# A change to a kernel

A Trainium2 kernel in Tile. Each change is traced through the code before it is run; then its result is given, and at the end why.

## The inputs

From the reference program:

~~~python
D_MODEL = 2048
BATCH = 1
SEQ = 256
DEPTH = 2
N_MIXERS = 2
N_ATTN = (DEPTH + 1) // 2
N_HGRN = DEPTH // 2
ATTN_HEAD_DIM = 64
ATTN_HEADS = D_MODEL // ATTN_HEAD_DIM
ATTN_KV_HEADS = ATTN_HEADS // 8
ATTN_GROUP = ATTN_HEADS // ATTN_KV_HEADS
WINDOW = 128
BLOCK = 128
ATTN_Q_DIM = ATTN_HEADS * ATTN_HEAD_DIM
ATTN_KV_DIM = ATTN_KV_HEADS * ATTN_HEAD_DIM
ATTN_IN_DIM = ATTN_Q_DIM + 2 * ATTN_KV_DIM
ATTN_SCALE = 1.0 / math.sqrt(ATTN_HEAD_DIM)
HGRN_EXPAND = 128
HGRN_HEADS = D_MODEL // HGRN_EXPAND
HGRN_DK = HGRN_EXPAND
HGRN_DV = D_MODEL // HGRN_HEADS
HGRN_FDIM = HGRN_HEADS * HGRN_DK
HGRN_IDIM = HGRN_HEADS * HGRN_DV
HGRN_IN_DIM = 2 * HGRN_FDIM + 2 * HGRN_IDIM
HGRN_SCALE = 1.0 / math.sqrt(HGRN_DK)
CHUNK = 64
D_FF = 4 * D_MODEL
N_MOD = 6
EPS = 1e-6
kernel_name = "hybrid_swa_hgrn2_block"
_first_inputs = setup_inputs
_narrow_inputs = setup_inputs
~~~

The reference program's inputs, by name, type and shape:

~~~text
x: float32 [1, 256, 2048]
c: float32 [1, 2048]
mod_w: float32 [2, 2048, 12288]
mod_b: float32 [2, 12288]
norm_mix: float32 [2, 2048]
norm_mlp: float32 [2, 2048]
attn_w_in: float32 [1, 2048, 2560]
attn_w_out: float32 [1, 2048, 2048]
attn_q_gain: float32 [1, 64]
attn_k_gain: float32 [1, 64]
attn_sinks: float32 [1, 32]
hgrn_w_in: float32 [1, 2048, 8192]
hgrn_w_out: float32 [1, 2048, 2048]
hgrn_o_gain: float32 [1, 16, 128]
hgrn_lb_logits: float32 [2, 2048]
mlp_w1: float32 [2, 2048, 8192]
mlp_w2: float32 [2, 8192, 2048]
~~~

## The kernel

This version passes the check below. Parts that the changes do not touch are left out, as marked.

~~~python
from contextlib import ExitStack
import concourse.bass as bass
import concourse.tile as tile
from concourse import mybir
from concourse._compat import with_exitstack
F32 = mybir.dt.float32
F32R = mybir.dt.float32r
I32 = mybir.dt.int32
AF = mybir.ActivationFunctionType
ALU = mybir.AluOpType
AX = mybir.AxisListType
P = 128
T = 256
D = 2048
KB = 16
F = 8192
NCHUNK = F // D
EPS = 1e-6
HEADS = 32
HD = 64
NQ = 16
HG = 16
NRAW = 5
LAG = 2
GA = 12
DT = 3
DV = 1
UN = 3
NB = 4
NW = 5
@with_exitstack
def trunk(ctx, tc, a, out):
    nc = tc.nc
    pe, dve, act, sp, pool_q = nc.tensor, nc.vector, nc.scalar, nc.sync, nc.gpsimd
    const = ctx.enter_context(tc.tile_pool(name="const", bufs=1))
    wpool = ctx.enter_context(tc.tile_pool(name="wpool", bufs=NW))
    xpool = ctx.enter_context(tc.tile_pool(name="xpool", bufs=1))
    tmp = ctx.enter_context(tc.tile_pool(name="tmp", bufs=2))
    psum = ctx.enter_context(tc.tile_pool(name="psum", bufs=1, space=bass.MemoryType.PSUM))
    cst = const.tile([P, 547], F32, tag="cst", name="cst")
    sp.dma_start(out=cst, in_=a["cst"])
    cond = const.tile([P, D], F32, tag="cond", name="cond")
    xt = [xpool.tile([P, 4, T], F32, tag=f"x{k}", name=f"x{k}") for k in range(4)]
    X = [xt[k // 4][:, k % 4, :] for k in range(KB)]
    ccol, ident, sel = cst[:, 0:16], cst[:, 16:144], cst[:, 144:176]
    kq, ogain, sink2 = cst[:, 176:178], cst[:, 178:194], cst[:, 194:258]
    lbl = cst[:, 258:290].rearrange("p (a b) -> p a b", a=2)
# ... lines 48 to 50 left out
    ones = const.tile([P, P], F32, tag="ones", name="ones")
    dve.memset(ones, 1.0)
    epsc = const.tile([P, 1], F32, tag="epsc", name="epsc")
    dve.memset(epsc, EPS)
    mods = const.tile([P, 2, 96], F32, tag="mods", name="mods")
    cth = const.tile([P, KB], F32, tag="cth", name="cth")
# ... lines 57 to 59 left out
    for i in range(4):
        cd = tmp.tile([P, 4, P], F32, tag="w", name="cd", bufs=3)
        for j in range(4):
            dve.tensor_scalar(out=cd[:, j, :], in0=ident, scalar1=ccol[:, 4 * i + j:4 * i + j + 1],
                              scalar2=None, op0=ALU.mult)
        cb = psum.tile([P, 2 * T], F32, tag="mm", name="cb", bufs=3)
        pe.matmul(cb, lhsT=ones, rhs=cd, start=True, stop=True)
        act.copy(out=cond[:, i * 2 * T:(i + 1) * 2 * T], in_=cb)
    lb = const.tile([P, HG], F32, tag="lb", name="lb")
    om = const.tile([P, HG], F32, tag="om", name="om")
# ... lines 70 to 81 left out
    def rsqrt(v, y, t, b):
        dve.tensor_scalar(out=y.bitcast(I32), in0=v.bitcast(I32), scalar1=-0.5,
                          scalar2=float(0x5F3759DF), op0=ALU.mult, op1=ALU.add)
        dve.tensor_scalar(out=b, in0=v, scalar1=-0.5, scalar2=None, op0=ALU.mult)
        for _ in range(3):
            dve.tensor_tensor(out=t, in0=y, in1=y, op=ALU.mult)
            dve.tensor_tensor(out=t, in0=t, in1=b, op=ALU.mult)
            dve.scalar_tensor_tensor(out=y, in0=t, scalar=1.5, in1=y, op0=ALU.add, op1=ALU.mult)
    seq = []
    wpos = []
    def put(items, mod_items=(), per=None):
        mod_items = list(mod_items)
        n = len(items)
        done = 0
        for i, it in enumerate(items):
            want = -(-len(mod_items) * (i + 1) // n) if per is None else min(len(mod_items), per(i))
            while done < want:
                seq.append(mod_items[done])
                done += 1
            wpos.append(len(seq))
            seq.append(("w", len(wpos) - 1, it))
        seq.extend(mod_items[done:])
    def mods_of(l, which, k0=0, n=KB):
        return [("m", l, which * 16 + j) for j in range(k0, k0 + n)]
    def two(l, w1, w2, k0, n):
        return [e for p in zip(mods_of(l, w1, k0, n), mods_of(l, w2, k0, n)) for e in p]
    def gsets(sets_, base):
        return [("g", l, w * 16 + k, q, a["mod_g"][base + s, q])
                for s, (l, w, k) in enumerate(sets_) for q in range(4)]
    SH1, SC1, G1, SH2, SC2, G2 = range(6)
    KH = KB // 2
    seq += two(0, SC1, SH1, 0, KH)
    put([a["ain"][0, i] for i in range(10)], two(0, SC1, SH1, KH, KH), per=lambda i: (3 * i) // 2)
    put([a["ain"][1, i] for i in range(10)],
        gsets([(0, G1, 4 * s) for s in range(4)], 0), per=lambda i: 4 * ((i + 1) // 2) if i < 9 else 16)
    put([a["aout"][n] for n in range(16)],
        gsets([(0, w, k) for k in (0, 4) for w in (SC2, SH2)], 4) + two(0, SC2, SH2, KH, KH),
        per=lambda i: GA if i < 2 else GA + (i - 1) * (32 - GA) // 14)
    put([a["m1h"][0, i] for i in range(8)])
    put([a["m1h"][1, i] for i in range(8)])
    rest = []
    for c in range(NCHUNK):
        if c > 0:
            rest += [a["mlp1a"][(c - 1) * 16 + n] for n in range(16)]
        rest += [a["mlp2"][0, n * NCHUNK + c] for n in range(16)]
    put(rest, mods_of(0, G2) + two(1, SC1, SH1, 0, KB) + mods_of(1, G1))
    put([a["hin"][i] for i in range(64)], (two(1, SC2, SH2, 0, KB))[:26])
    put([a["hout"][n] for n in range(16)], (two(1, SC2, SH2, 0, KB))[26:], per=lambda i: i + 1)
    rest = []
    for c in range(NCHUNK):
        rest += [a["mlp1b"][c * 16 + n] for n in range(16)]
        rest += [a["mlp2"][1, n * NCHUNK + c] for n in range(16)]
    put(rest, mods_of(1, G2), per=lambda i: i // 4 + 1)
    raws = {}
    st = {"load": 0, "prep": 0, "w": 0}
    W = {}
    ready = set()
    def load_to(p):
        while st["load"] <= p and st["load"] < len(seq):
            e = seq[st["load"]]
            r = wpool.tile([P, D], F32, tag="raw", name="raw", bufs=NRAW)
            sp.dma_start(out=r, in_=a["mod_w"][e[1], e[2]] if e[0] == "m" else e[-1])
            raws[st["load"]] = r
            st["load"] += 1
    load_to(1)
    for k in range(4):
        sp.dma_start(out=xt[k], in_=a["x"][k])
    def prep_one():
        p = st["prep"]
# ... lines 151 to 159 left out
        else:
            W[e[1]] = []
            for i in range(2):
                part = r[:, i * (D // 2):(i + 1) * (D // 2)]
                wh = wpool.tile([P, D // 2], F32R, tag="wh", name="wh")
                wl = wpool.tile([P, D // 2], F32R, tag="wl", name="wl")
                act.copy(out=wh, in_=part)
                dve.tensor_tensor(out=wl, in0=part, in1=wh.bitcast(F32), op=ALU.subtract)
                W[e[1]].append((wh, wl))
        st["prep"] += 1
        if e[0] == "m":
            ready.add(e[1:])
        load_to(p + NRAW)
    def gemv(l, col, q, r):
# ... lines 174 to 179 left out
        if q == 3:
            row = wt(2 * T)
            act.copy(out=row, in_=gv)
            def fin():
                tp = psum.tile([P, 4, P], F32, tag="sm", name="gt", bufs=1)
                for j in range(4):
                    pe.transpose(tp[:, j, :], row[:, j * P:(j + 1) * P], ident)
                dve.tensor_reduce(out=mods[:, l, col:col + 4],
                                  in_=tp.rearrange("p j (g c) -> p j g c", c=32)[:, :, :, 0],
                                  axis=AX.X, op=ALU.add)
                ready.update((l, col + j) for j in range(4))
            fin()
    def prep_mods(l, which, upto=KB):
        while any((l, which * 16 + k) not in ready for k in range(upto)):
            if any(e[0] == "m" and e[1:] == (l, which * 16 + k) or e[0] == "g" and e[1] == l
                   and 0 <= which * 16 + k - e[2] < 4
                   for k in range(upto) for e in seq[st["prep"]:]):
                prep_one()
            else:
                hook()
    class Feed:
        def __init__(self, l, half, rbs):
            self.a, self.k, self.H = (l, half, rbs), 0, []
        def poll(self, upto=KB):
            l, half, rbs = self.a
            while self.k < upto and all((l, w * 16 + self.k + j) in ready for j in range(2)
                                        for w in ((SH1, SC1) if half == 0 else (SH2, SC2))):
                mod_prep(l, half, self.k, 2)
                for j in range(2):
                    self.H.append(make_h(l, half, rbs, self.k + j, 0))
                self.k += 2
        def need(self, upto):
            while self.k < upto:
                l, half, _ = self.a
                sh, sc = (SH1, SC1) if half == 0 else (SH2, SC2)
                prep_mods(l, sh, self.k + 2)
                prep_mods(l, sc, self.k + 2)
                self.poll(upto)
    def ahead(extra):
        w = min(st["w"] + extra, len(wpos) - 1)
        while st["prep"] <= wpos[w]:
            prep_one()
    bg = []
    bgst = {"slot": 0, "n": 0}
    def later(delay, fn):
        bg.append((bgst["slot"] + delay, bgst["n"], fn))
        bgst["n"] += 1
        bg.sort(key=lambda e: (e[0], e[1]))
    def hook():
        bgst["slot"] += 1
        while bg and bg[0][0] <= bgst["slot"]:
            bg.pop(0)[2]()
    def flush():
        while bg:
            hook()
    def mmtile():
        return psum.tile([P, 2 * T], F32, tag="mm", name="mm", bufs=3)
    def wtile(key, kb):
        wh, wl = W[key][kb // KH]
        c = slice((kb % KH) * P, (kb % KH + 1) * P)
        return wh[:, c], wl[:, c]
    def mm_std(op, evac, count=1):
        keys = list(range(st["w"], st["w"] + count))
        ahead(count - 1)
        pss = [mmtile() for _ in keys]
        for kb in range(KB):
            while op[kb] is None:
                hook()
            for i, key in enumerate(keys):
                wh, wl = wtile(key, kb)
                pe.matmul(pss[i], lhsT=wh, rhs=op[kb][:, :2 * T], start=(kb == 0), stop=False)
                pe.matmul(pss[i][:, :T], lhsT=wl, rhs=op[kb][:, :T], start=False,
                          stop=(kb == KB - 1))
                if (kb * count + i) % 4 == 3:
                    hook()
        for i, key in enumerate(keys):
            evac(pss[i])
            W.pop(key)
        st["w"] += count
        ahead(LAG - 1)
    def three(ps, wh, wl, o, first, last):
        pe.matmul(ps, lhsT=wh, rhs=o[:, :T], start=first, stop=False)
        pe.matmul(ps, lhsT=wh, rhs=o[:, T:2 * T], start=False, stop=False)
        pe.matmul(ps, lhsT=wl, rhs=o[:, :T], start=False, stop=last)
    def mm_u(op, evac):
        key = st["w"]
        ahead(0)
        ps = mmtile()
        for kb in range(KB):
            wh, wl = wtile(key, kb)
            u = op[kb]
            pe.matmul(ps[:, :T + 2], lhsT=wh, rhs=u[:, :T + 2], start=(kb == 0), stop=False)
            pe.matmul(ps[:, :T], lhsT=wh, rhs=u[:, T + 2:], start=False, stop=False)
            pe.matmul(ps[:, :T + 2], lhsT=wl, rhs=u[:, :T + 2], start=False, stop=(kb == KB - 1))
            if kb % 4 == 3:
                hook()
        sc = tmp.tile([P, 1], F32, tag="swc", name="swc", bufs=4)
        dve.tensor_reduce(out=sc, in_=ps[:, T:T + 2], axis=AX.X, op=ALU.add)
        evac(ps[:, :T], sc)
        W.pop(key)
        st["w"] += 1
        ahead(LAG - 1)
    def mm_half(op, half, evac):
        key = st["w"]
        ahead(0)
        ps = mmtile()
# ... lines 286 to 295 left out
        ahead(LAG - 1)
    def mm_v(op, half, ps, first, last):
        key = st["w"]
        ahead(0)
# ... lines 300 to 316 left out
    def wt(cols=T, name="w"):
        return tmp.tile([P, cols], F32, tag="w", name=name, bufs=3)
    def total(ps, out_t):
        t = wt()
        act.copy(out=t, in_=ps[:, T:])
        dve.tensor_tensor(out=out_t, in0=ps[:, :T], in1=t, op=ALU.add)
    def hilo(opt, src_t):
        act.copy(out=opt[:, :T], in_=src_t)
        dve.tensor_tensor(out=opt[:, T:2 * T], in0=src_t, in1=opt[:, :T].bitcast(F32), op=ALU.subtract)
    nstate = {}
    def norm_add(kb):
        sq = wt()
        act.activation(out=sq, in_=X[kb], func=AF.Square)
        if kb == 0:
            nstate["ss"] = psum.tile([P, T], F32, tag="pv", name="ss", bufs=1)
        g = slice((kb % 4) * 32, (kb % 4 + 1) * 32)
        pe.matmul(nstate["ss"][g, :], lhsT=ones[:, :32], rhs=sq, start=(kb < 4), stop=(kb >= 12))
        if kb == KB - 1:
            nstate["sc"] = wt()
            act.copy(out=nstate["sc"], in_=nstate["ss"])
    def norm_rstd():
        ss = psum.tile([P, 2], F32, tag="sm", name="sst", bufs=1)
# ... lines 339 to 341 left out
        sm = tmp.tile([P, 8], F32, tag="nsm", name="nsm")
# ... lines 343 to 345 left out
        dg = tmp.tile([P, T], F32, tag="dg", name="dg", bufs=1)
# ... lines 347 to 350 left out
    def norm_bcast():
        rb = psum.tile([P, T], F32, tag="sm", name="rb", bufs=1)
        pe.matmul(rb, lhsT=ones, rhs=nstate["dg"], start=True, stop=True)
        rbs = tmp.tile([P, T], F32, tag="rbs", name="rbs", bufs=1)
        act.copy(out=rbs, in_=rb)
        return rbs
    def norm_finish():
        norm_rstd()
        return norm_bcast()
    gsc = const.tile([P, 4, KB], F32, tag="gsc", name="gsc")
    def mod_bias(l, which, k0=0, n=KB):
        s = mods[:, l, which * 16 + k0: which * 16 + k0 + n]
        dve.tensor_tensor(out=s, in0=s, in1=modb[:, l, which * 16 + k0: which * 16 + k0 + n],
                          op=ALU.add)
    def mod_prep(l, half, k0=0, n=KB):
        sh, sc = (SH1, SC1) if half == 0 else (SH2, SC2)
        mod_bias(l, sh, k0, n)
        mod_bias(l, sc, k0, n)
        g = l * 2 + half
        dve.scalar_tensor_tensor(out=gsc[:, g, k0:k0 + n],
                                 in0=mods[:, l, sc * 16 + k0: sc * 16 + k0 + n], scalar=1.0,
                                 in1=gains[:, g, k0:k0 + n], op0=ALU.add, op1=ALU.mult)
    def make_h(l, half, rbs, kb, s):
        sh = SH1 if half == 0 else SH2
        g = l * 2 + half
        t = tmp.tile([P, T], F32, tag="ht", name="ht", bufs=2)
        dve.scalar_tensor_tensor(out=t, in0=X[kb], scalar=gsc[:, g, kb:kb + 1], in1=rbs,
                                 op0=ALU.mult, op1=ALU.mult)
        shc = mods[:, l, sh * 16 + kb: sh * 16 + kb + 1]
        h = optile(sets[s], kb)
        act.activation(out=h[:, :T], in_=t, func=AF.Identity, bias=shc)
        dve.scalar_tensor_tensor(out=h[:, T:2 * T], in0=t, scalar=shc, in1=h[:, :T].bitcast(F32),
                                 op0=ALU.add, op1=ALU.subtract)
        return h
    sets = ["h", "o"]
    def optile(s, kb, dt=F32R):
        return xpool.tile([P, 2 * T + 2], dt, tag=f"{s}{kb}", name=f"{s}{kb}")
    def make_u(l, half, kb):
        g = gsc[:, l * 2 + half, kb:kb + 1]
        u = optile(sets[0], kb)
        act.activation(out=u[:, :T], in_=X[kb], func=AF.Copy, scale=g)
        act.copy(out=u[:, T:T + 2], in_=ustate["sw"][:, kb, :].bitcast(F32))
        dve.scalar_tensor_tensor(out=u[:, T + 2:], in0=X[kb], scalar=g, in1=u[:, :T].bitcast(F32),
                                 op0=ALU.mult, op1=ALU.subtract)
        return u
    def start_u(l, half):
        sh = SH1 if half == 0 else SH2
        c = mods[:, l, sh * 16: sh * 16 + KB]
        sw = tmp.tile([P, KB, 2], F32R, tag="sw", name="swt", bufs=1)
        act.copy(out=sw[:, :, 0], in_=c)
        dve.tensor_tensor(out=sw[:, :, 1], in0=c, in1=sw[:, :, 0].bitcast(F32), op=ALU.subtract)
        ustate["sw"] = sw
        ustate["next"] = (l, half)
        ustate["U"] = [None] * KB
    def resid(l, which, n, ps):
        y = wt()
        total(ps, y)
        dve.scalar_tensor_tensor(out=X[n], in0=y, scalar=mods[:, l, which * 16 + n: which * 16 + n + 1],
                                 in1=X[n], op0=ALU.mult, op1=ALU.add)
    def evac_res(l, which, n):
        def f(ps):
            resid(l, which, n, ps)
            finish_x(n)
        return f
    ustate = {"U": None, "next": None}
    def finish_x(n):
        if ustate["next"] is not None:
            ustate["U"][n] = make_u(*ustate["next"], n)
        if n < KB - 1:
            later(2, lambda: norm_add(n))
        elif ustate["next"] is None:
            norm_add(n)
    for k in range(KB):
# ... lines 424 to 427 left out
    H = feed.H
    ahead(LAG - 1)
    O = [None] * KB
    with tc.tile_pool(name="attn", bufs=2) as ap:
        dist = ap.tile([P, T], F32, tag="dist", name="dist", bufs=1)
        pool_q.dma_start(out=dist, in_=a["dist"])
        kz = [ap.tile([P, 2, T], F32, tag=f"kz{g}", name=f"kz{g}", bufs=1) for g in range(4)]
        for t in kz:
            dve.memset(t, 0.0)
        vnat = ap.tile([P, 2, T], F32, tag="vnat", name="vnat", bufs=1)
        kqs = ap.tile([P, 1], F32, tag="kqs", name="kqs", bufs=1)
        dve.scalar_tensor_tensor(out=kqs, in0=kq[:, 0:1], scalar=HD ** -0.5, in1=kq[:, 1:2],
                                 op0=ALU.mult, op1=ALU.mult)
        sl = [slice(hh * HD, (hh + 1) * HD) for hh in range(2)]
        cut = [slice(0, P), slice(P, 384)]
        qts = {}
        rq = {}
        def flat(t):
            return t.rearrange("p a b -> p (a b)")
        def head_rstd(sqs):
            ss = psum.tile([P, T], F32, tag="sm", name="ssq", bufs=1)
            for u, sq in enumerate(sqs):
                pe.matmul(ss[32 * u:32 * u + 32, :], lhsT=sel, rhs=sq, start=True, stop=True)
            n = 32 * len(sqs)
            sc = wt()
            act.copy(out=sc[:n], in_=ss[:n])
            box = {}
            def fin():
                tp = psum.tile([P, 2, P], F32, tag="sm", name="sst", bufs=1)
                for b in range(2):
                    pe.transpose(tp[:, b, :n], sc[:n, b * P:(b + 1) * P], ident[:n, :n])
                v = ap.tile([P, 4, 8], F32, tag="qw", name="qw", bufs=2)
                m = 2 * n // 16
                for b in range(2):
                    dve.tensor_scalar(
                        out=v[:, 0, :m].rearrange("p (u b h) -> p u b h", b=2, h=2)[:, :, b, :],
                        in0=tp[:, b, :n].rearrange("p (u c) -> p u c", c=32)[:, :, :2],
                        scalar1=1.0 / HD, scalar2=EPS, op0=ALU.mult, op1=ALU.add)
                rsqrt(v[:, 0, :m], v[:, 1, :m], v[:, 2, :m], v[:, 3, :m])
                return v[:, 1, :]
            return fin
        def evac_k(ps, part):
            ks = ap.tile([P, 2 * T], F32, tag="qt", name="ks", bufs=3)
            dve.tensor_tensor(out=ks, in0=ps, in1=part, op=ALU.add)
            sq = wt(2 * T)
            act.activation(out=sq, in_=ks, func=AF.Square)
            def f1():
                fin = head_rstd([sq[:, u * T:(u + 1) * T] for u in range(2)])
                later(1, lambda: f2(fin))
            def f2(fin):
                r = fin()
                rx = wt(2 * T)
                dve.tensor_copy(out=rx.rearrange("p (c d) -> p c d", d=HD),
                                in_=r[:, :8].unsqueeze(2).to_broadcast([P, 8, HD]))
                later(1, lambda: f3(rx))
            def f3(rx):
                rb = psum.tile([P, 2 * T], F32, tag="sm", name="rbk", bufs=1)
                for i in range(4):
                    pe.matmul(rb[:, i * P:(i + 1) * P], lhsT=rx[:, i * P:(i + 1) * P], rhs=ident,
                              start=True, stop=True)
                kn = ap.tile([P, 2, T], F32, tag="qt", name="kn", bufs=3)
                dve.scalar_tensor_tensor(out=flat(kn), in0=ks, scalar=kqs[:, 0:1], in1=rb,
                                         op0=ALU.mult, op1=ALU.mult)
                for g in range(4):
                    j, hh = divmod(g, 2)
                    act.copy(out=kz[g][sl[hh], hh, :], in_=kn[sl[hh], j, :])
                    pool_q.dma_start(out=kz[g][sl[1 - hh], 1 - hh, :], in_=kn[sl[hh], j, :])
            later(1, f1)
        def evac_q(i, ps, part):
            qt = ap.tile([P, 2 * T], F32, tag="qt", name="qt", bufs=3)
            dve.tensor_tensor(out=qt, in0=ps, in1=part, op=ALU.add)
            sq = wt(2 * T)
            act.activation(out=sq, in_=qt, func=AF.Square)
            for u in range(2):
                qts[2 * i + u] = qt[:, u * T:(u + 1) * T]
            sqs = [sq[:, u * T:(u + 1) * T] for u in range(2)]
            def f1():
                fin = head_rstd(sqs)
                later(1, lambda: f2(fin))
            def f2(fin):
                rq[i] = fin()
                for j in range(2):
                    later(1 + 2 * j, lambda n=2 * i + j: pair(n))
            later(1, f1)
        def pair(n):
            g, r = n // 4, n % 2
            qt = qts.pop(n)
            S1 = psum.tile([P, 2, T], F32, tag="sA", name="S1", bufs=2)
            S0 = psum.tile([P, 2, P], F32, tag="sA", name="S0", bufs=2)
            pe.matmul(S0, lhsT=qt[:, :P], rhs=kz[g][:, :, :P], start=True, stop=True)
            pe.matmul(S1, lhsT=qt[:, P:], rhs=kz[g], start=True, stop=True)
            Ss = [S0, S1]
            sm = ap.tile([P, 5, 4], F32, tag="asm", name="asm", bufs=2)
            m, nm, es, l, ri = (sm[:, i, :] for i in range(5))
            L = ap.tile([P, 2, 384], F32, tag="L", name="L", bufs=2)
            Ls = [L[:, hh, :] for hh in range(2)]
            for hh in range(2):
                slope = 2.0 ** (-8.0 * (2 * n + hh + 1) / HEADS)
                bt = tmp.tile([P, T], F32, tag="dg", name="bias", bufs=1)
                act.activation(out=bt, in_=dist, func=AF.Copy, scale=slope)
                for b in range(2):
                    c = 4 * r + 2 * b + hh
                    dve.scalar_tensor_tensor(out=Ls[hh][:, cut[b]], in0=Ss[b][:, hh, :],
                                             scalar=rq[n // 2][:, c:c + 1], in1=bt[:, P * (1 - b):],
                                             op0=ALU.mult, op1=ALU.add)
# ... lines 533 to 535 left out
            dve.tensor_tensor(out=m, in0=m, in1=sink2[:, 4 * n:4 * n + 4], op=ALU.max)
            dve.tensor_scalar(out=nm, in0=m, scalar1=-1.0, scalar2=None, op0=ALU.mult)
            dve.tensor_tensor(out=es, in0=sink2[:, 4 * n:4 * n + 4], in1=m, op=ALU.subtract)
            act.activation(out=es, in_=es, func=AF.Exp)
            for hh in range(2):
                for b in range(2):
                    i = 2 * hh + b
                    act.activation(out=Ls[hh][:, cut[b]], in_=Ls[hh][:, cut[b]], func=AF.Exp,
                                   bias=nm[:, i:i + 1], accum_out=l[:, i:i + 1])
            dve.tensor_tensor(out=l, in0=l, in1=es, op=ALU.add)
            dve.reciprocal(out=ri, in_=l)
            for hh in range(2):
                for b in range(2):
                    i = 2 * hh + b
                    if b == 0:
                        act.activation(out=Ls[hh][:, cut[b]], in_=Ls[hh][:, cut[b]], func=AF.Copy,
                                       scale=ri[:, i:i + 1])
                    else:
                        dve.tensor_scalar(out=Ls[hh][:, cut[b]], in0=Ls[hh][:, cut[b]],
                                          scalar1=ri[:, i:i + 1], scalar2=None, op0=ALU.mult)
            later(DT, lambda: pair_t(n, Ls))
        def pair_t(n, Ls):
            PTs = []
            for hh in range(2):
                pt = psum.tile([P, 384], F32, tag="pt", name="pt", bufs=1)
                for i in range(3):
                    pe.transpose(pt[:, i * P:(i + 1) * P], Ls[hh][:, i * P:(i + 1) * P], ident)
                PT = tmp.tile([P, 384], F32, tag="ht", name="PT", bufs=2)
                act.copy(out=PT, in_=pt)
                PTs.append(PT)
            later(DV, lambda: pair_v(n, PTs))
        def pair_v(n, PTs):
            g = n // 4
            pv = psum.tile([P, T], F32, tag="pv", name="pv", bufs=1)
            vc = slice(g * HD, (g + 1) * HD)
            for hh in range(2):
                pe.matmul(pv[sl[hh], :], lhsT=vnat[:, 0, vc], rhs=PTs[hh][:, :T],
                          start=True, stop=False)
            for hh in range(2):
                pe.matmul(pv[sl[hh], P:], lhsT=vnat[:, 1, vc], rhs=PTs[hh][:, T:],
                          start=False, stop=True)
            o = optile("o", n)
            hilo(o, pv)
            O[n] = o
        parts = []
        for p in range(10):
            part = optile("o", p if p < 6 else p + 6, F32)[:, :2 * T]
            parts.append(part)
            if p == 1:
                ps = mmtile()
                mm_v(H, 0, ps, True, True)
                act.copy(out=part, in_=ps)
                ahead(LAG - 1)
                feed.poll()
            else:
                mm_half(H, 0, lambda ps: act.copy(out=part, in_=ps))
                feed.poll()
        feed.need(KB)
        ahead(LAG - 1)
        for p in range(10):
            if p == 0:
                mm_half(H, 1, lambda ps: evac_k(ps, parts[0]))
            elif p == 1:
                ps = mmtile()
                mm_v(H, 1, ps, True, True)
                dve.tensor_tensor(out=flat(vnat), in0=ps, in1=parts[1], op=ALU.add)
                ahead(LAG - 1)
            else:
                mm_half(H, 1, lambda ps: evac_q(p - 2, ps, parts[p]))
        first_out = {}
        def ev0(j):
            def f(ps):
                if j == 0:
                    mod_bias(0, G1)
                evac_res(0, G1, j)(ps)
            return f
        cnt = iter(range(2))
        mm_std(O, lambda ps: ev0(next(cnt))(ps), count=2)
        flush()
    for n in range(2, KB):
        mm_std(O, evac_res(0, G1, n))
    flush()
    def mlp_layer(l, H, last):
        mp_name = f"mlp{l}"
        with tc.tile_pool(name=mp_name, bufs=1) as mp:
            acc2 = [None] * 8
            acc = [None] * KB
            def acc_tile(n):
                if n % 2 == 0:
                    acc2[n // 2] = mp.tile([P, 2 * T], F32, tag=f"acc{n // 2}", name=f"acc{n // 2}")
                acc[n] = acc2[n // 2][:, (n % 2) * T:(n % 2 + 1) * T]
            def relu2(A, n, t):
                dve.scalar_tensor_tensor(out=t, in0=t, scalar=0.0, in1=t, op0=ALU.max, op1=ALU.mult)
                A[n] = optile(sets[1], n)
                hilo(A[n], t)
            def evac1(A, n):
                def f(ps):
                    t = wt()
                    total(ps, t)
                    relu2(A, n, t)
                return f
            def evac2(c, n):
                def f(ps):
                    if c == 0:
                        acc_tile(n)
                        total(ps, acc[n])
                        return
                    t = wt()
                    act.copy(out=t, in_=ps[:, T:])
                    dve.tensor_tensor(out=acc[n], in0=acc[n], in1=t, op=ALU.add)
                    dve.tensor_tensor(out=acc[n], in0=ps[:, :T], in1=acc[n], op=ALU.add)
                    if c == NCHUNK - 1:
                        dve.scalar_tensor_tensor(
                            out=X[n], in0=acc[n], scalar=mods[:, l, G2 * 16 + n: G2 * 16 + n + 1],
                            in1=X[n], op0=ALU.mult, op1=ALU.add)
                        if last:
                            act.dma_start(out=out[n], in_=X[n])
                        else:
                            finish_x(n)
                return f
            for c in range(NCHUNK):
                A = [None] * KB
                n0 = 0
                if c == 0 and l == 0:
# ... lines 660 to 662 left out
                    H = feed.H
                    ahead(LAG - 1)
                    parts = []
                    for p in range(8):
                        part = mp.tile([P, 2 * T], F32, tag=f"acc{p}", name=f"part{p}")
# ... lines 668 to 673 left out
                        def ev(ps):
                            t2 = wt(2 * T)
                            dve.tensor_tensor(out=t2, in0=ps, in1=parts[p], op=ALU.add)
                            for u in range(2):
                                relu2(A, 2 * p + u, t2[:, u * T:(u + 1) * T])
                        mm_half(H, 1, ev)
                    n0 = 16
                elif c == 0:
                    H, n0 = start_phase(l, 1, UN,
                                        lambda i: mp.tile([P, T], F32, tag=f"ud{i}", name=f"ud{i}"),
# ... lines 684 to 703 left out
    def start_phase(l, half, count, alloc, sink):
        U = ustate["U"]
# ... lines 706 to 708 left out
        def more_h(n):
            for k in range(len(H), min(KB, n)):
                H.append(make_h(l, half, box["rbs"], k, 0))
        def s2():
            box["rbs"] = norm_bcast()
        def s1():
            norm_rstd()
            later(NB, s2)
        def s0():
            norm_add(KB - 1)
            later(1, s1)
        later(1, s0)
        def evac():
            while done:
                i, ps, sc = done.pop(0)
                t = alloc(i)
                dve.tensor_tensor(out=t, in0=ps, in1=box["rbs"], op=ALU.mult)
                dve.tensor_scalar(out=t, in0=t, scalar1=sc, scalar2=None, op0=ALU.add)
                sink(i, t)
# ... lines 728 to 736 left out
    hp = hpool.enter_context(tc.tile_pool(name="hgrn", bufs=1))
    cmask = hp.tile([P, T], I32, tag="cmask", name="cmask")
    pool_q.dma_start(out=cmask, in_=a["cmask"])
    at = [hp.tile([P, T], F32, tag=f"at{i}", name=f"at{i}") for i in range(2)]
    aps = [psum.tile([P, T], F32, tag="sA", name="A", bufs=2) for _ in range(2)]
    for t in at + aps:
        dve.memset(t, 0.0)
    O = [None] * KB
    fk, gts, vns, cur = {}, {}, {}, {}
    def htile(name, bufs=1, cols=T):
        return hp.tile([P, cols], F32, tag=name, name=name, bufs=bufs)
    def c4(t):
        return t.rearrange("p (c s) -> p c s", s=64)
    def c2(t):
        return t.rearrange("p (c s) -> p c s", s=P)
    def f_tile(h):
        if h % 2 == 0:
            cur["fl"] = htile("fl", 2, 2 * T)
            cur["kk"] = htile("kk", 2, 2 * T)
        c = slice((h % 2) * T, (h % 2 + 1) * T)
        fk[h] = (cur["fl"][:, c], cur["kk"][:, c])
        return fk[h][0]
    def g_tile(h):
        gts[h] = htile("g", 3)
        return gts[h]
# ... lines 762 to 775 left out
    def evac_g(h):
        g = gts[h]
        th = wt()
        act.activation(out=th, in_=g, func=AF.Tanh, scale=0.5)
        dve.scalar_tensor_tensor(out=g, in0=th, scalar=1.0, in1=g, op0=ALU.add, op1=ALU.mult)
        dve.tensor_scalar(out=g, in0=g, scalar1=0.5, scalar2=ogain[:, h:h + 1],
                          op0=ALU.mult, op1=ALU.mult)
    def evac_hq(h, ps):
# ... lines 784 to 788 left out
        b, kk = fk.pop(h)
        sc = 0.5 * P ** -0.5
        bp = tmp.tile([P, T], F32, tag="dg", name="bp", bufs=1)
        bx = tmp.tile([P, T], F32, tag="ht", name="bx", bufs=2)
        qa, ka = htile("qa"), htile("ka")
        qb, kd = htile("qb", 1, P), htile("kd", 1, P)
        dve.tensor_tensor(out=c4(bp), in0=c4(b), in1=c4(b)[:, :, 31:32].to_broadcast([P, 4, 64]),
                          op=ALU.subtract)
        dve.tensor_tensor(out=c2(bx), in0=c2(b), in1=c2(b)[:, :, 63:64].to_broadcast([P, 2, P]),
                          op=ALU.subtract)
        act.activation(out=qa, in_=bp, func=AF.Exp)
        act.activation(out=ka, in_=bp, func=AF.Exp, scale=-1.0)
        act.activation(out=c2(bx)[:, :, :64], in_=c2(bx)[:, :, :64], func=AF.Exp, scale=-1.0)
        act.activation(out=c2(bx)[:, :, 64:], in_=c2(bx)[:, :, 64:], func=AF.Exp)
        act.activation(out=kd, in_=b[:, :P], func=AF.Exp, scale=-1.0, bias=b[:, P - 1:P])
        act.activation(out=qb, in_=b[:, P:], func=AF.Exp)
        dve.scalar_tensor_tensor(out=qa, in0=q, scalar=sc, in1=qa, op0=ALU.mult, op1=ALU.mult)
        dve.tensor_tensor(out=ka, in0=kk, in1=ka, op=ALU.mult)
        dve.tensor_tensor(out=c2(bx)[:, :, :64], in0=c2(kk)[:, :, :64], in1=c2(bx)[:, :, :64],
                          op=ALU.mult)
        dve.scalar_tensor_tensor(out=c2(bx)[:, :, 64:], in0=c2(q)[:, :, 64:], scalar=sc,
                                 in1=c2(bx)[:, :, 64:], op0=ALU.mult, op1=ALU.mult)
        dve.tensor_tensor(out=kd, in0=kk[:, :P], in1=kd, op=ALU.mult)
        dve.scalar_tensor_tensor(out=qb, in0=q[:, P:], scalar=sc, in1=qb, op0=ALU.mult, op1=ALU.mult)
        later(5, lambda: stage1(h, qa, ka, bx, kd, qb))
    def stage1(h, qa, ka, bx, kd, qb):
        A = aps[h % 2]
        tp = psum.tile([P, P], F32, tag="pt", name="tp", bufs=1)
        pe.transpose(tp, kd, ident)
        for b in range(2):
            for c in (2 * b, 2 * b + 1):
                r0, c0 = (c % 2) * 64, c * 64
                pe.matmul(A[r0:r0 + 32, c0:c0 + 64], lhsT=ka[:, c0:c0 + 32], rhs=qa[:, c0:c0 + 64],
                          start=True, stop=True)
                pe.matmul(A[r0 + 32:r0 + 64, c0 + 32:c0 + 64], lhsT=ka[:, c0 + 32:c0 + 64],
                          rhs=qa[:, c0 + 32:c0 + 64], start=True, stop=True)
            pe.matmul(A[:64, b * P + 64:(b + 1) * P], lhsT=bx[:, b * P:b * P + 64],
                      rhs=bx[:, b * P + 64:(b + 1) * P], start=True, stop=True)
        kt = htile("kt", 1, P)
        act.copy(out=kt, in_=tp)
        dve.copy_predicated(at[h % 2], cmask, A)
        later(2, lambda: stage2(h, kt, qb))
    def stage2(h, kt, qb):
        vn = vns[h // 2]
        vc = slice((h % 2) * P, (h % 2 + 1) * P)
        up = psum.tile([P, P], F32, tag="pt", name="up", bufs=1)
        pe.matmul(up, lhsT=kt, rhs=vn[:, 0, vc], start=True, stop=True)
        S = htile("S", 1, P)
        act.copy(out=S, in_=up)
        on = psum.tile([P, 2, P], F32, tag="pv", name="on", bufs=1)
        A = at[h % 2]
        for b in range(2):
            pe.matmul(on[:, b, :], lhsT=A[:, b * P:(b + 1) * P], rhs=vn[:, b, vc],
                      start=(b == 0), stop=False)
        later(1, lambda: stage3(h, on, qb, S))
    def stage3(h, on, qb, S):
        pe.matmul(on[:, 1, :], lhsT=qb, rhs=S, start=False, stop=True)
        sm = tmp.tile([P, 8], F32, tag="hsm", name="hsm", bufs=2)
        ob = tmp.tile([P, T], F32, tag="rbs", name="ob", bufs=1)
        for b in range(2):
            act.activation(out=ob[:, b * P:(b + 1) * P], in_=on[:, b, :], func=AF.Square,
                           accum_out=sm[:, b:b + 1])
        dve.tensor_scalar(out=sm[:, 0:2], in0=sm[:, 0:2], scalar1=1.0 / P, scalar2=EPS,
                          op0=ALU.mult, op1=ALU.add)
        rsqrt(sm[:, 0:2], sm[:, 2:4], sm[:, 4:6], sm[:, 6:8])
        for b in range(2):
            act.activation(out=ob[:, b * P:(b + 1) * P], in_=on[:, b, :], func=AF.Copy,
                           scale=sm[:, 2 + b:3 + b])
        later(3, lambda: stage4(h, ob))
    def stage4(h, ob):
        ot = psum.tile([P, T], F32, tag="sm", name="ot", bufs=1)
        for b in range(2):
            pe.transpose(ot[:, b * P:(b + 1) * P], ob[:, b * P:(b + 1) * P], ident)
        g = gts.pop(h)
        dve.tensor_tensor(out=g, in0=ot, in1=g, op=ALU.mult)
        O[h] = optile(sets[1], h)
        hilo(O[h], g)
    def evac_fg(r, h, ps):
        if r < 2:
            total(ps, f_tile(h))
            evac_f(h)
        else:
            total(ps, g_tile(h))
            evac_g(h)
    H, n0 = start_phase(1, 0, UN, lambda i: f_tile(i) if i < 2 else g_tile(i - 2),
                        lambda i, t: evac_f(i) if i < 2 else evac_g(i - 2))
    for i in range(n0, 64):
        G, r = divmod(i, 8)
        if r < 2:
            mm_std(H, lambda ps: evac_fg(0, 2 * G + r, ps))
        elif r in (2, 6):
            mm_std(H, lambda ps: evac_fg(2, 2 * G + (r - 2) // 4, ps))
        elif r == 3:
            ps = mmtile()
            mm_v(H, 0, ps, True, False)
            ahead(LAG - 1)
        elif r == 4:
            mm_v(H, 1, ps, False, True)
            vn = hp.tile([P, 2, T], F32, tag="vn", name="vn", bufs=2)
            act.copy(out=vn.rearrange("p a b -> p (a b)"), in_=ps)
            vns[G] = vn
            ahead(LAG - 1)
        else:
            mm_std(H, lambda ps: evac_hq(2 * G + (r - 5) // 2, ps))
    mod_bias(1, G1)
    prep_mods(1, SH2)
    prep_mods(1, SC2)
    mod_prep(1, 1)
    start_u(1, 1)
    cnt = iter(range(2))
    mm_std(O, lambda ps: evac_res(1, G1, next(cnt))(ps), count=2)
    flush()
    hpool.close()
    for n in range(2, KB):
        mm_std(O, evac_res(1, G1, n))
    flush()
    mlp_layer(1, None, True)
def layout(inputs):
    import numpy as np
    def units(w, nk):
        k, n = w.shape
        u = w.reshape(nk, KB, P, n // P, P).transpose(3, 0, 2, 1, 4)
        return np.ascontiguousarray(u.reshape((n // P) * nk, P, D))
# ... lines 912 to 916 left out
    def gset(col):
        g = i["mod_w"][0][:, col * P:(col + 4) * P].reshape(4, 4, P, 2 * T)
        return g.transpose(0, 2, 1, 3).reshape(4, P, D)
# ... lines 920 to 922 left out
    def halves(u):
        n = u.shape[0]
        v = u.reshape(n // 2, 2, P, 2, D // 2).transpose(3, 0, 2, 1, 4)
        return np.ascontiguousarray(v.reshape(2, n // 2, P, D))
    def vpairs(w):
        v = w.reshape(2, KB // 2, P, w.shape[1] // T, T).transpose(3, 0, 2, 1, 4)
        return np.ascontiguousarray(v.reshape(-1, 2, P, D))
# ... lines 930 to 949 left out
    sel = np.zeros((P, 32), f)
# ... lines 951 to 969 left out
def kernel(**inputs):
# ... lines 971 to 976 left out
    for name, v in r.items():
        key = f"in_{name}_dram"
        arrays[key] = v
        a[name] = nc.dram_tensor(key, v.shape, mybir.dt.from_np(v.dtype), kind="ExternalInput").ap()
    out = nc.dram_tensor("out_dram", (KB, P, T), F32, kind="ExternalOutput").ap()
# ... lines 982 to 987 left out
~~~

## The check

Each version is built for the chip and then run in the instruction-level simulator with its race detector on. The run must end, and the outputs must be finite and agree with the reference within bounds. A version can fail by a data race, a semaphore race, a deadlock, NaN or inf, wrong values, a read of memory that it has not written, or a refusal by the build. The simulator fills memory that was never written with NaN and refuses most reads of bytes that still belong to an earlier tile. Tile gives a tile its slot at its first write; tiles of one tag take their slots in the order in which the code first writes them, while other ready work may be reordered; a deadlock over slots is found when the kernel is built.

## Change 1, to the kernel above

~~~diff
--- before.py
+++ after.py
@@ -28,10 +28,27 @@
 UN = 3
 NB = 4
 NW = 5
+class Queue:
+    def __init__(self, tc, engine, last, pin):
+        self.tc, self.engine, self.last, self.pin = tc, engine, last, pin
+    def __getattr__(self, name):
+        fn = getattr(self.engine, name)
+        def call(*args, **kw):
+            r = fn(*args, **kw)
+            if self.pin and self.last:
+                self.tc.add_manual_dep(
+                    r.ins, self.last[-1],
+                    mybir.DependencyInfo(mybir.DependencyClass.NoSync, mybir.DependencyReason.DATA),
+                    reason="issue order")
+            self.last[:] = [r.ins.name]
+            return r
+        return call
 @with_exitstack
 def trunk(ctx, tc, a, out):
     nc = tc.nc
-    pe, dve, act, sp, pool_q = nc.tensor, nc.vector, nc.scalar, nc.sync, nc.gpsimd
+    dve, act, sp, pool_q = nc.vector, nc.scalar, nc.sync, nc.gpsimd
+    last = []
+    pe, pep = Queue(tc, nc.tensor, last, False), Queue(tc, nc.tensor, last, True)
     const = ctx.enter_context(tc.tile_pool(name="const", bufs=1))
     wpool = ctx.enter_context(tc.tile_pool(name="wpool", bufs=NW))
     xpool = ctx.enter_context(tc.tile_pool(name="xpool", bufs=1))
@@ -125,8 +142,8 @@
             rest += [a["mlp1a"][(c - 1) * 16 + n] for n in range(16)]
         rest += [a["mlp2"][0, n * NCHUNK + c] for n in range(16)]
     put(rest, mods_of(0, G2) + two(1, SC1, SH1, 0, KB) + mods_of(1, G1))
-    put([a["hin"][i] for i in range(64)], (two(1, SC2, SH2, 0, KB))[:26])
-    put([a["hout"][n] for n in range(16)], (two(1, SC2, SH2, 0, KB))[26:], per=lambda i: i + 1)
+    put([a["hin"][i] for i in range(64)], two(1, SC2, SH2, 0, KB))
+    put([a["hout"][n] for n in range(16)])
     rest = []
     for c in range(NCHUNK):
         rest += [a["mlp1b"][c * 16 + n] for n in range(16)]
@@ -183,7 +200,7 @@
             def fin():
                 tp = psum.tile([P, 4, P], F32, tag="sm", name="gt", bufs=1)
                 for j in range(4):
-                    pe.transpose(tp[:, j, :], row[:, j * P:(j + 1) * P], ident)
+                    pep.transpose(tp[:, j, :], row[:, j * P:(j + 1) * P], ident)
                 dve.tensor_reduce(out=mods[:, l, col:col + 4],
                                   in_=tp.rearrange("p j (g c) -> p j g c", c=32)[:, :, :, 0],
                                   axis=AX.X, op=ALU.add)
@@ -238,7 +255,7 @@
         wh, wl = W[key][kb // KH]
         c = slice((kb % KH) * P, (kb % KH + 1) * P)
         return wh[:, c], wl[:, c]
-    def mm_std(op, evac, count=1):
+    def mm_std(op, evac, count=1, fold=False):
         keys = list(range(st["w"], st["w"] + count))
         ahead(count - 1)
         pss = [mmtile() for _ in keys]
@@ -247,9 +264,12 @@
                 hook()
             for i, key in enumerate(keys):
                 wh, wl = wtile(key, kb)
-                pe.matmul(pss[i], lhsT=wh, rhs=op[kb][:, :2 * T], start=(kb == 0), stop=False)
-                pe.matmul(pss[i][:, :T], lhsT=wl, rhs=op[kb][:, :T], start=False,
-                          stop=(kb == KB - 1))
+                if fold:
+                    three(pss[i][:, :T], wh, wl, op[kb], kb == 0, kb == KB - 1)
+                else:
+                    pe.matmul(pss[i], lhsT=wh, rhs=op[kb][:, :2 * T], start=(kb == 0), stop=False)
+                    pe.matmul(pss[i][:, :T], lhsT=wl, rhs=op[kb][:, :T], start=False,
+                              stop=(kb == KB - 1))
                 if (kb * count + i) % 4 == 3:
                     hook()
         for i, key in enumerate(keys):
@@ -403,9 +423,7 @@
         ustate["next"] = (l, half)
         ustate["U"] = [None] * KB
     def resid(l, which, n, ps):
-        y = wt()
-        total(ps, y)
-        dve.scalar_tensor_tensor(out=X[n], in0=y, scalar=mods[:, l, which * 16 + n: which * 16 + n + 1],
+        dve.scalar_tensor_tensor(out=X[n], in0=ps[:, :T], scalar=mods[:, l, which * 16 + n: which * 16 + n + 1],
                                  in1=X[n], op0=ALU.mult, op1=ALU.add)
     def evac_res(l, which, n):
         def f(ps):
@@ -447,7 +465,7 @@
         def head_rstd(sqs):
             ss = psum.tile([P, T], F32, tag="sm", name="ssq", bufs=1)
             for u, sq in enumerate(sqs):
-                pe.matmul(ss[32 * u:32 * u + 32, :], lhsT=sel, rhs=sq, start=True, stop=True)
+                pep.matmul(ss[32 * u:32 * u + 32, :], lhsT=sel, rhs=sq, start=True, stop=True)
             n = 32 * len(sqs)
             sc = wt()
             act.copy(out=sc[:n], in_=ss[:n])
@@ -455,7 +473,7 @@
             def fin():
                 tp = psum.tile([P, 2, P], F32, tag="sm", name="sst", bufs=1)
                 for b in range(2):
-                    pe.transpose(tp[:, b, :n], sc[:n, b * P:(b + 1) * P], ident[:n, :n])
+                    pep.transpose(tp[:, b, :n], sc[:n, b * P:(b + 1) * P], ident[:n, :n])
                 v = ap.tile([P, 4, 8], F32, tag="qw", name="qw", bufs=2)
                 m = 2 * n // 16
                 for b in range(2):
@@ -483,7 +501,7 @@
             def f3(rx):
                 rb = psum.tile([P, 2 * T], F32, tag="sm", name="rbk", bufs=1)
                 for i in range(4):
-                    pe.matmul(rb[:, i * P:(i + 1) * P], lhsT=rx[:, i * P:(i + 1) * P], rhs=ident,
+                    pep.matmul(rb[:, i * P:(i + 1) * P], lhsT=rx[:, i * P:(i + 1) * P], rhs=ident,
                               start=True, stop=True)
                 kn = ap.tile([P, 2, T], F32, tag="qt", name="kn", bufs=3)
                 dve.scalar_tensor_tensor(out=flat(kn), in0=ks, scalar=kqs[:, 0:1], in1=rb,
@@ -514,8 +532,8 @@
             qt = qts.pop(n)
             S1 = psum.tile([P, 2, T], F32, tag="sA", name="S1", bufs=2)
             S0 = psum.tile([P, 2, P], F32, tag="sA", name="S0", bufs=2)
-            pe.matmul(S0, lhsT=qt[:, :P], rhs=kz[g][:, :, :P], start=True, stop=True)
-            pe.matmul(S1, lhsT=qt[:, P:], rhs=kz[g], start=True, stop=True)
+            pep.matmul(S0, lhsT=qt[:, :P], rhs=kz[g][:, :, :P], start=True, stop=True)
+            pep.matmul(S1, lhsT=qt[:, P:], rhs=kz[g], start=True, stop=True)
             Ss = [S0, S1]
             sm = ap.tile([P, 5, 4], F32, tag="asm", name="asm", bufs=2)
             m, nm, es, l, ri = (sm[:, i, :] for i in range(5))
@@ -559,7 +577,7 @@
             for hh in range(2):
                 pt = psum.tile([P, 384], F32, tag="pt", name="pt", bufs=1)
                 for i in range(3):
-                    pe.transpose(pt[:, i * P:(i + 1) * P], Ls[hh][:, i * P:(i + 1) * P], ident)
+                    pep.transpose(pt[:, i * P:(i + 1) * P], Ls[hh][:, i * P:(i + 1) * P], ident)
                 PT = tmp.tile([P, 384], F32, tag="ht", name="PT", bufs=2)
                 act.copy(out=PT, in_=pt)
                 PTs.append(PT)
@@ -569,10 +587,10 @@
             pv = psum.tile([P, T], F32, tag="pv", name="pv", bufs=1)
             vc = slice(g * HD, (g + 1) * HD)
             for hh in range(2):
-                pe.matmul(pv[sl[hh], :], lhsT=vnat[:, 0, vc], rhs=PTs[hh][:, :T],
+                pep.matmul(pv[sl[hh], :], lhsT=vnat[:, 0, vc], rhs=PTs[hh][:, :T],
                           start=True, stop=False)
             for hh in range(2):
-                pe.matmul(pv[sl[hh], P:], lhsT=vnat[:, 1, vc], rhs=PTs[hh][:, T:],
+                pep.matmul(pv[sl[hh], P:], lhsT=vnat[:, 1, vc], rhs=PTs[hh][:, T:],
                           start=False, stop=True)
             o = optile("o", n)
             hilo(o, pv)
@@ -610,10 +628,10 @@
                 evac_res(0, G1, j)(ps)
             return f
         cnt = iter(range(2))
-        mm_std(O, lambda ps: ev0(next(cnt))(ps), count=2)
+        mm_std(O, lambda ps: ev0(next(cnt))(ps), count=2, fold=True)
         flush()
     for n in range(2, KB):
-        mm_std(O, evac_res(0, G1, n))
+        mm_std(O, evac_res(0, G1, n), fold=True)
     flush()
     def mlp_layer(l, H, last):
         mp_name = f"mlp{l}"
@@ -814,15 +832,15 @@
     def stage1(h, qa, ka, bx, kd, qb):
         A = aps[h % 2]
         tp = psum.tile([P, P], F32, tag="pt", name="tp", bufs=1)
-        pe.transpose(tp, kd, ident)
+        pep.transpose(tp, kd, ident)
         for b in range(2):
             for c in (2 * b, 2 * b + 1):
                 r0, c0 = (c % 2) * 64, c * 64
-                pe.matmul(A[r0:r0 + 32, c0:c0 + 64], lhsT=ka[:, c0:c0 + 32], rhs=qa[:, c0:c0 + 64],
+                pep.matmul(A[r0:r0 + 32, c0:c0 + 64], lhsT=ka[:, c0:c0 + 32], rhs=qa[:, c0:c0 + 64],
                           start=True, stop=True)
-                pe.matmul(A[r0 + 32:r0 + 64, c0 + 32:c0 + 64], lhsT=ka[:, c0 + 32:c0 + 64],
+                pep.matmul(A[r0 + 32:r0 + 64, c0 + 32:c0 + 64], lhsT=ka[:, c0 + 32:c0 + 64],
                           rhs=qa[:, c0 + 32:c0 + 64], start=True, stop=True)
-            pe.matmul(A[:64, b * P + 64:(b + 1) * P], lhsT=bx[:, b * P:b * P + 64],
+            pep.matmul(A[:64, b * P + 64:(b + 1) * P], lhsT=bx[:, b * P:b * P + 64],
                       rhs=bx[:, b * P + 64:(b + 1) * P], start=True, stop=True)
         kt = htile("kt", 1, P)
         act.copy(out=kt, in_=tp)
@@ -832,17 +850,17 @@
         vn = vns[h // 2]
         vc = slice((h % 2) * P, (h % 2 + 1) * P)
         up = psum.tile([P, P], F32, tag="pt", name="up", bufs=1)
-        pe.matmul(up, lhsT=kt, rhs=vn[:, 0, vc], start=True, stop=True)
+        pep.matmul(up, lhsT=kt, rhs=vn[:, 0, vc], start=True, stop=True)
         S = htile("S", 1, P)
         act.copy(out=S, in_=up)
         on = psum.tile([P, 2, P], F32, tag="pv", name="on", bufs=1)
         A = at[h % 2]
         for b in range(2):
-            pe.matmul(on[:, b, :], lhsT=A[:, b * P:(b + 1) * P], rhs=vn[:, b, vc],
+            pep.matmul(on[:, b, :], lhsT=A[:, b * P:(b + 1) * P], rhs=vn[:, b, vc],
                       start=(b == 0), stop=False)
         later(1, lambda: stage3(h, on, qb, S))
     def stage3(h, on, qb, S):
-        pe.matmul(on[:, 1, :], lhsT=qb, rhs=S, start=False, stop=True)
+        pep.matmul(on[:, 1, :], lhsT=qb, rhs=S, start=False, stop=True)
         sm = tmp.tile([P, 8], F32, tag="hsm", name="hsm", bufs=2)
         ob = tmp.tile([P, T], F32, tag="rbs", name="ob", bufs=1)
         for b in range(2):
@@ -854,11 +872,11 @@
         for b in range(2):
             act.activation(out=ob[:, b * P:(b + 1) * P], in_=on[:, b, :], func=AF.Copy,
                            scale=sm[:, 2 + b:3 + b])
-        later(3, lambda: stage4(h, ob))
+        later(7, lambda: stage4(h, ob))
     def stage4(h, ob):
         ot = psum.tile([P, T], F32, tag="sm", name="ot", bufs=1)
         for b in range(2):
-            pe.transpose(ot[:, b * P:(b + 1) * P], ob[:, b * P:(b + 1) * P], ident)
+            pep.transpose(ot[:, b * P:(b + 1) * P], ob[:, b * P:(b + 1) * P], ident)
         g = gts.pop(h)
         dve.tensor_tensor(out=g, in0=ot, in1=g, op=ALU.mult)
         O[h] = optile(sets[1], h)
@@ -896,11 +914,11 @@
     mod_prep(1, 1)
     start_u(1, 1)
     cnt = iter(range(2))
-    mm_std(O, lambda ps: evac_res(1, G1, next(cnt))(ps), count=2)
+    mm_std(O, lambda ps: evac_res(1, G1, next(cnt))(ps), count=2, fold=True)
     flush()
     hpool.close()
     for n in range(2, KB):
-        mm_std(O, evac_res(1, G1, n))
+        mm_std(O, evac_res(1, G1, n), fold=True)
     flush()
     mlp_layer(1, None, True)
 def layout(inputs):
~~~

### Trace

1. The diff in order.
- `Queue` wraps `nc.tensor`. `pe` only records the last instruction name. `pep` also adds a NoSync edge to it.
- `put` for `hin` takes all 32 `two(1, SC2, SH2, 0, KB)` items (26 before), and `hout` takes none (tag `raw`, `mods`).
- `gemv`'s `fin` transposes use `pep` (PSUM `sm`).
- `mm_std` gains `fold`, which calls `three` on `pss[i][:, :T]` (PSUM `mm`).
- `resid` drops `total` and the `w` tiles, and reads `ps[:, :T]`.
- Matmuls in `head_rstd`, `f3`, `pair`, `pair_t`, `pair_v` use `pep` (`sm`, `sA`, `pt`, `pv`).
- Both output projections pass `fold=True`.
- `stage1` to `stage4` use `pep`; `stage4` is delayed by 7 instead of 3 (tags `rbs`, `g`, `h`, `sm`).

2. `Queue`. `self.last[:] = [r.ins.name]` mutates one list shared by both wrappers, so `pep` sees calls made through `pe`. The parameters called `last` in `three` and `mlp_layer` are local and do not disturb the object. The edge goes from the new instruction to a name already issued on the same engine, so edges alone always point backward and form no cycle. The first call is `pe.matmul(cb, ...)`, and an empty list is guarded by `self.last`. No semaphore is added by hand.

3. Fold. Does `three(pss[i][:, :T], wh, wl, op[kb], kb == 0, kb == KB - 1)` compute the same sum? Before: `wh*o[:, :512]` gave hi in columns 0..255 and lo in 256..511, `wl*hi` went on 0..255, and `total` added the halves. Now wh·hi, wh·lo and wl·hi all accumulate into columns 0..255. At kb=0 the first matmul has start=True and the other two False; at kb=15 the last has stop=True. Only one start is issued per bank: `mmtile` is 512 fp32, 2 KiB, so with `count=2` the two keys occupy two banks and neither start clears the other's bits, as the Trainium skill's PSUM page describes the zero region. The sum is the same.

4. Who reads columns 256..511 afterwards? `resid` reads only `ps[:, :T]`. The printed callers of `evac_res` are the four `mm_std` calls, and all four pass `fold=True`. `evac2`, `evac1`, `evac_fg` still use `total` with unfolded calls. `three` is bound in `trunk` before any fold call runs. Operand legality: `dve.scalar_tensor_tensor` takes one PSUM tensor (`ps`) and one SBUF tensor (`X[n]`); the PSUM page allows one PSUM tensor input. `hilo` writes `o[:, :512]`, so all operands exist.

5. Modulation order. For 64 `hin` units, `want = ceil(32*(i+1)/64)`: 1 at i=0, 16 at i=31, 32 at i=63. All 32 items therefore precede `hin[63]` and are prepared by the `ahead` call for it. `prep_mods(1, SH2)` and `prep_mods(1, SC2)` then find everything in `ready` and neither prepare weights early nor hook. Readers of those columns (`mod_prep(1, 1)`, `start_u(1, 1)`) come later. `wpos` is computed by the same function, so its indices stay consistent.

6. Does the delay of 7 break `ob` (tag `rbs`, one slot)? `mm_std` with count 1 hooks at kb=3, 7, 11, 15, four slots per unit. Let `evac_hq(2G)` run at slot s, the end of r=5. Then stage1 is at s+5, stage2 at s+7, stage3 at s+8, stage4 at s+15. `evac_hq(2G+1)` is at the end of r=7, s+8; its stage3 is at s+16. So the transposes that read `ob(2G)` precede in the code, by one slot, the first write of `ob(2G+1)`. The next even head is at least six units after r=7. The margin is one slot, but the order holds; r=6 and r=7 are printed `mm_std` units, so it does not rest on the hidden `mm_v`.

7. `g` has three slots. `g(2G)` is made at r=2 and `g(2G+1)` at r=6; `g(2G+3)`, at r=6 of the next group, needs `g(2G)` released. stage4(2G) at s+15 falls in r=1 of the next group if r=0 and r=1 hook four times, as printed. It is earlier in the code, so it closes.

8. `qb`, one slot, is read by pinned stage3 at s+8, inside the last hook of r=7, and `evac_hq(2G+1)` rewrites it only after that loop. `S`, `kt`, `qa`, `kd` are consumed by s+8 or earlier. `on` (`pv`) lives s+7 to s+8, the next at s+15.

9. The last heads: for h=15, s is the end of unit 63. stage4(14) falls 7 slots later and stage4(15) 15 later. `mm_std(O, count=2)` hooks after every second kb, giving 7 hooks by kb=13, so `O[14]` exists at kb=14. At kb=15 `while op[kb] is None: hook()` runs the rest. `pss` holds two `mm` banks, while the stages use `pt`, `pv`, `sm`, `sA`, so nothing waits on `pss`.

10. Can pinning close a slot cycle? That needs a pinned PE op that the release of tile A waits for, placed in the code after a PE op that depends on a tile B waiting for A's slot. In attention: `L` has two slots, `pair_t` is at +3. Pairs of one unit are 2 slots apart. `mm_half` is left out, so its hook count is unknown; with four per unit pairs run at 3, 5, 7, 9, and `L(n+2)` at t+4 follows `pair_t(n)` at t+3. With fewer hooks a cycle through `sA` is possible, but the printed lines do not show that.

11. Others in attention. `PT` (`ht`, two slots) is read at +1, the next pair's at +2 under that spacing. `sq` and `sc` hold at most two of the three `w` slots, so `row` in `gemv` always has one to cycle through, and its transposes follow its own matmuls. O tiles `o4` and `o5` follow the reads of `parts[4]` and `parts[5]`. `gemv`'s own PSUM tag is not printed. The `wh` tiles: `ahead(LAG - 1)` holds two keys, four of five slots, and older readers come earlier in the code.

12. Weighing. No fault is shown by the printed lines. The folded sum is complete, its readers match, and the new orders run with the code. The riskiest new access is the write of `ob` in the next `stage3` against the later `stage4`, closed by s+15 before s+16 from `later(7, ...)`. The residual doubt is a slot cycle in attention through the unprinted `mm_half` hook count. The forecast is a pass.

Verdict before the run: it passes the check (chance of passing: 80 in 100).

### Result

The version passed the check.

## Why change 1 passed

A near version deadlocked:

~~~text
DeadlockException: Deadlock detected!
Tile mm_15932 (needed by I-15933, InstMatmult from kernel.py::282) is waiting for a slot of tag 'mm' (without tag= or offset=, a tile's tag is its name) of pool 'psum' (bufs=3); all of that tag's slots are held by mm_15707, mm_15708, mm_15878.
Tile wh_15688 (needed by I-15690, InstTensorCopy from kernel.py::184) is waiting for a slot of tag 'wh' (without tag= or offset=, a tile's tag is its name) of pool 'wpool' (bufs=5); all of that tag's slots are held by wh_15538, wh_15652, wh_15666, wh_15675, wh_15679.
[cut]
~~~

From that version to this one (the hunks that bear on the fault; 11 others are left out):

~~~diff
--- before.py
+++ after.py
@@ -29,19 +29,17 @@
 NB = 4
 NW = 5
-class Ordered:
-    def __init__(self, tc, engine):
-        self.tc, self.engine, self.last, self.on = tc, engine, None, True
+class Queue:
+    def __init__(self, tc, engine, last, pin):
+        self.tc, self.engine, self.last, self.pin = tc, engine, last, pin
     def __getattr__(self, name):
         fn = getattr(self.engine, name)
         def call(*args, **kw):
             r = fn(*args, **kw)
-            if name.startswith("dma"):
-                return r
-            if self.on and self.last is not None:
+            if self.pin and self.last:
                 self.tc.add_manual_dep(
-                    r.ins, self.last,
+                    r.ins, self.last[-1],
                     mybir.DependencyInfo(mybir.DependencyClass.NoSync, mybir.DependencyReason.DATA),
-                    reason="program order")
-            self.last = r.ins.name
+                    reason="issue order")
+            self.last[:] = [r.ins.name]
             return r
         return call
@@ -49,6 +47,7 @@
 def trunk(ctx, tc, a, out):
     nc = tc.nc
-    pe, dve, act, sp, pool_q = nc.tensor, nc.vector, nc.scalar, nc.sync, nc.gpsimd
-    dve = Ordered(tc, dve)
+    dve, act, sp, pool_q = nc.vector, nc.scalar, nc.sync, nc.gpsimd
+    last = []
+    pe, pep = Queue(tc, nc.tensor, last, False), Queue(tc, nc.tensor, last, True)
     const = ctx.enter_context(tc.tile_pool(name="const", bufs=1))
     wpool = ctx.enter_context(tc.tile_pool(name="wpool", bufs=NW))
@@ -144,6 +143,6 @@
         rest += [a["mlp2"][0, n * NCHUNK + c] for n in range(16)]
     put(rest, mods_of(0, G2) + two(1, SC1, SH1, 0, KB) + mods_of(1, G1))
-    put([a["hin"][i] for i in range(64)], (two(1, SC2, SH2, 0, KB))[:26])
-    put([a["hout"][n] for n in range(16)], (two(1, SC2, SH2, 0, KB))[26:], per=lambda i: i + 1)
+    put([a["hin"][i] for i in range(64)], two(1, SC2, SH2, 0, KB))
+    put([a["hout"][n] for n in range(16)])
     rest = []
     for c in range(NCHUNK):
~~~

The easiest place to break is the start of the layer-1 output projection, where `wh` has `NW = 5` slots. The near version left six `SC2`/`SH2` items before `hout` units 0 to 5, so after `ahead(LAG - 1)` had prepared units 0 and 1, `prep_mods(1, SH2)` prepared units 2 to 4 as well: ten `wh` tiles before the first projection matmul.

Its `dve = Ordered(tc, dve)` also kept DVE in program order. The `wl` subtract after wh_15688 therefore stood ahead of the `hilo` that writes `O[14]` and `O[15]`, which hooks create inside `mm_std`. That subtract needs wh_15688; its slot needs older halves read at kb 14 and 15; those matmuls need `O[14]` and `O[15]`.

The message fits: mm_15707 and mm_15708 are the `count=2` pair, and `resid` cannot free them. Likely wh_15538, wh_15652 and wh_15666 are second halves of units 0 to 2, wh_15675 and wh_15679 unit 3, and wh_15688 unit 4.

Here `put([a["hin"][i] for i in range(64)], two(1, SC2, SH2, 0, KB))` places all 32 items before `hin[63]`, so only two units (four tiles) are prepared. DVE is also unpinned, which protected the earlier kernel with its 26/6 split. The rule comes from the code and message.

On a chip. No chip run of this version is shown, and a pass in the simulator leaves that open.

The trace in hindsight. Step 5 bears on it, beside the unpinned DVE: all 32 items precede `hin[63]`, so `prep_mods` prepares no weights early; step 11 adds that two keys take four of five `wh` slots. The trace never joined these to the cycle through DVE order, `wh` and `O[14]`. Steps 6 to 9 recount correctly: stage4 at s+15 before the next stage3 at s+16, and seven hooks by kb=13. Step 10 left open a slot cycle through the hook count of `mm_half`; the pass settles that for this build. Step 11's limit of two `w` tiles for `sq` and `sc` rested partly on left-out lines and a guess.

To carry over. When an engine's program order is pinned or weight preparation is moved ahead, count the slots its early writes need, and check whether freeing them depends on work placed later in that same order.
